# A change to a kernel

A Trainium2 kernel in raw Bass. Each change is traced through the code before it is run; then its result is given, and at the end why.

## The inputs

From the reference program:

~~~python
D_MODEL = 1024
BATCH = 1
SEQ = 512
DEPTH = 2
N_MIXERS = 2
N_MLA_LAYERS = (DEPTH + 1) // 2
N_SWA_LAYERS = DEPTH // 2
N_DENSE_LAYERS = (DEPTH + 1) // 2
N_MOE_LAYERS = DEPTH // 2
MLA_HEADS = 8
MLA_Q_RANK = 256
MLA_KV_RANK = 256
MLA_NOPE_DIM = 128
MLA_ROPE_DIM = 64
MLA_V_DIM = 128
MLA_QK_DIM = MLA_NOPE_DIM + MLA_ROPE_DIM
MLA_DOWN_DIM = MLA_Q_RANK + MLA_KV_RANK + MLA_ROPE_DIM
ROPE_THETA = 10000.0
SWA_Q_HEADS = 16
SWA_KV_HEADS = 4
SWA_GROUP = SWA_Q_HEADS // SWA_KV_HEADS
SWA_HEAD_DIM = 64
SWA_WINDOW = 128
SWA_Q_DIM = SWA_Q_HEADS * SWA_HEAD_DIM
SWA_KV_DIM = SWA_KV_HEADS * SWA_HEAD_DIM
SWA_QKV_DIM = SWA_Q_DIM + 2 * SWA_KV_DIM
BLOCK = 128
FFN_DIM = 2816
N_EXPERTS = 8
TOP_K = 2
EXPERT_DIM = 2048
EPS = 1e-6
NEG_INF = -1e30
kernel_name = "hybrid_mla_swa_moe_encoder"
_drawn_inputs = setup_inputs
def setup_inputs(seed: int = 0) -> dict:
    key = jax.random.key(seed)
    ks = iter(jax.random.split(key, 32))
    def nrm(shape, fan_in):
        return jax.random.normal(next(ks), shape, jnp.float32) * (fan_in ** -0.5)
    def gain(shape):
        return 1.0 + 0.02 * jax.random.normal(next(ks), shape, jnp.float32)
    NA, NS, ND, NM = N_MLA_LAYERS, N_SWA_LAYERS, N_DENSE_LAYERS, N_MOE_LAYERS
    D = D_MODEL
    return {
        "x": jax.random.normal(next(ks), (BATCH, SEQ, D), jnp.float32),
        "mla_norm": gain((NA, D)),
        "mla_w_dqkv": nrm((NA, D, MLA_DOWN_DIM), D),
        "mla_q_norm": gain((NA, MLA_Q_RANK)),
        "mla_w_uq": nrm((NA, MLA_Q_RANK, MLA_HEADS, MLA_QK_DIM), MLA_Q_RANK),
        "mla_kv_norm": gain((NA, MLA_KV_RANK)),
        "mla_w_uk": nrm((NA, MLA_KV_RANK, MLA_HEADS, MLA_NOPE_DIM), MLA_KV_RANK),
        "mla_w_uv": nrm((NA, MLA_KV_RANK, MLA_HEADS, MLA_V_DIM), MLA_KV_RANK),
        "mla_w_o": nrm((NA, MLA_HEADS * MLA_V_DIM, D), MLA_HEADS * MLA_V_DIM),
        "swa_norm": gain((NS, D)),
        "swa_w_qkv": nrm((NS, D, SWA_QKV_DIM), D),
        "swa_sink": 0.5 * jax.random.normal(next(ks), (NS, SWA_Q_HEADS), jnp.float32),
        "swa_w_o": nrm((NS, SWA_Q_DIM, D), SWA_Q_DIM),
        "ffn_norm": gain((ND, D)),
        "ffn_w_gate": nrm((ND, D, FFN_DIM), D),
        "ffn_w_up": nrm((ND, D, FFN_DIM), D),
        "ffn_w_down": nrm((ND, FFN_DIM, D), FFN_DIM),
        "moe_norm": gain((NM, D)),
        "moe_router": nrm((NM, D, N_EXPERTS), D),
        "moe_w_gate": nrm((NM, N_EXPERTS, D, EXPERT_DIM), D),
        "moe_w_up": nrm((NM, N_EXPERTS, D, EXPERT_DIM), D),
        "moe_w_down": nrm((NM, N_EXPERTS, EXPERT_DIM, D), EXPERT_DIM),
        "final_norm": gain((D,)),
    }
def setup_inputs(seed=0):
    import zlib
    import numpy as np
    out = dict(_drawn_inputs(seed))
    spreads = {}
    factors = {'mla_norm': 4.83,
     'mla_q_norm': 5.288,
     'mla_kv_norm': 5.035,
     'final_norm': 8.0,
     'swa_norm': 8.0,
     'swa_sink': 8.0,
     'ffn_norm': 8.0,
     'moe_norm': 6.196}
    for name, (base, spread) in spreads.items():
        noise = np.random.default_rng([zlib.crc32(name.encode()), seed]).standard_normal(out[name].shape)
        drawn = base * np.exp(spread * noise) if base else spread * noise
        out[name] = __import__('jax').numpy.asarray(drawn.astype(out[name].dtype))
    for name, factor in factors.items():
        out[name] = (out[name] * factor).astype(out[name].dtype)
    return out
~~~

## The kernel

This version passes the check below. Parts that the changes do not touch are left out, as marked.

~~~python
from contextlib import ExitStack
import numpy as np
import concourse.bass as bass
from concourse import mybir
F32 = mybir.dt.float32
F32R = mybir.dt.float32r
I32 = mybir.dt.int32
ALU = mybir.AluOpType
ACT = mybir.ActivationFunctionType
AXX = mybir.AxisListType.X
P = 128
S = 512
D = 1024
NT = S // P
KD = D // P
EPS = 1e-6
QR = 256
KVR = 256
NOPE = 128
ROPE = 64
HEADS = 8
QK = NOPE + ROPE
DOWN = QR + KVR + ROPE
MLA_SCALE = QK ** -0.5
KVH = 4
GRP = 4
HD = 64
QH = KVH * GRP
SCALE8 = 8.0
SWA_SCALE = HD ** -0.5
WIN = 128
SPAN = 3 * P
FFN = 2816
NE = 8
ED = 2048
FB = 256
FEW = 32
FFN_STEPS = FFN // FB
MOE_STEPS = ED // FB
FFN_TOTAL = 2 * FFN_STEPS
CAP = S
BASE = 16640
def build_trunk(nc, a, out):
    hn_d = nc.dram_tensor("hn_rows", [S, D], F32, kind="Internal").ap()
    y_d = nc.dram_tensor("expert_rows", [2 * S, D], F32, kind="Internal").ap()
    def at(name, shape, offset, dt=F32):
        return nc.alloc_sbuf_tensor_at(name, shape, dt, offset=offset)
    class Region:
        def __init__(self, start, end):
            self.at, self.end = start, end
# ... lines 51 to 57 left out
    H = fixed("H", [P, NT, D])
    GB = [fixed("gain_a", [P, D]), fixed("gain_b", [P, D])]
    XG = [fixed("rows_a", [P, D]), fixed("rows_b", [P, D])]
    IDN = fixed("identity", [P, P])
    TRI = fixed("earlier", [P, P])
    ONES = fixed("ones", [P, P])
    small = lambda n, w, dt=F32: fixed(n, [P, w], dt)
    SS, SD, RS = small("mean_square", NT), small("std", NT), small("rstd", NT)
    EPSC = small("eps", 1)
    CNT = small("counts", NE + 1, I32)
    LST = small("slot_tokens", NE * NT, I32)
    LSM = small("slot_rows", NE * NT, I32)
    LSG = small("slot_gather", NE * NT, I32)
    G12 = small("gates", 2 * NT)
    AREA = fixed.at
# ... lines 73 to 100 left out
    f_xh = r("xT_hi", [P, KD, 2 * P], F32R)
    f_xl = r("xT_lo", [P, KD, 2 * P], F32R)
# ... lines 103 to 107 left out
    RAW = r.at
    ROUTED = AREA + 4 * KD * S + 2048
# ... lines 110 to 120 left out
    s_xT = at("swa_xT", [P, KD, S], AREA)
    PARTS = (RAW, RAW + 6 * 8192, RAW + 10 * 8192)
# ... lines 123 to 158 left out
    g_val = r("slot_values", [P, 2 * NT, NE * NT])
    g_lf = r("list_f", [P, NE * NT])
    g_cf = r("counts_f", [P, NE + 1])
    r = Region(AREA, 229344)
    y_rows = [r(f"y{i}", [P, 2, D]) for i in range(2)]
    y_out = [r(f"out{i}", [P, D]) for i in range(2)]
    ctx = ExitStack()
    with ctx:
        PS = ctx.enter_context(nc.psum_tensor("PS", [P, 8, 512], F32))
        sem = lambda n: ctx.enter_context(nc.semaphore(n))
# ... lines 169 to 175 left out
        ss_ready, std_ready, xn_ready, xT_tr, xT_ev = (
            sem(n) for n in ("ss_ready", "std_ready", "xn_ready", "xT_tr", "xT_ev"))
# ... lines 178 to 184 left out
        raw_g = [[sem(f"raw_g{i}{j}") for j in range(2)] for i in range(2)]
        raw_d = [sem(f"raw_d{i}") for i in range(2)]
        hi_g, hi_d, lo_g, lo_d = (sem(n) for n in ("hi_g", "hi_d", "lo_g", "lo_d"))
        xu_tr, xhi_ev, xlo_ev, gu_done, sg_done, h_ready, ht_tr, hth_done, htl_done, down_done, out_free = (
            sem(n) for n in ("xu_tr", "xhi_ev", "xlo_ev", "gu_done", "sg_done", "h_ready", "ht_tr",
                             "hth_done", "htl_done", "down_done", "out_free"))
        q_done, q_ev, sv_done, sv_ev, ss_done, st_ready, sm_ready, se_done, sp_ready, st_tr, spt_ev, spv_done, so_ev = (
            sem(n) for n in ("q_done", "q_ev", "sv_done", "sv_ev", "ss_done", "st_ready", "sm_ready", "se_done",
# ... lines 193 to 195 left out
        lg_done, d_ready, e_ready, m_ready, rk_done, cnt_ready, hot_ready, list_done = (
            sem(n) for n in ("lg_done", "d_ready", "e_ready", "m_ready", "rk_done", "cnt_ready", "hot_ready",
                             "list_done"))
        xg_ready = [sem(f"xg_ready{i}") for i in range(2)]
        yo_ready, y_free, y_all, lsg_ready = sem("yo_ready"), sem("y_free"), sem("y_all"), sem("lsg_ready")
# ... lines 201 to 203 left out
        o_st = [sem(f"o_st{i}") for i in range(2)]
        block = ctx.enter_context(nc.Block())
        WIDE = (0, 1, 2, 3)
        U_MOE, S_MOE = 2, FFN_TOTAL
        ONE, TWO, FEWER = (1, False), (2, False), (1, True)
        def shares(kind, k):
            nt, few = kind
            return (k,) if nt == 1 and not few else (k // 2, k // 2)
        def steps(eng, s0, par0, n, step, more):
            assert more or n % 2
            step(s0, par0, 0, True)
            step(s0 + 1, 1 - par0, 1, True)
            with eng.Fori(0, (n - 2) // 2) as j:
                step(s0 + (j * 2 + 2), par0, 2, True)
                step(s0 + (j * 2 + 3), 1 - par0, 2, True)
            if n % 2:
                step(s0 + (n - 1), par0, 2, more)
        def by_count(eng, n, body):
            with eng.If(n > P + FEW):
                body(TWO)
            with eng.Else():
                with eng.If(n > P):
                    body(FEWER)
                with eng.Else():
                    body(ONE)
        @block.sync
        def _(sp):
            def gain(dst, src, s):
                sp.dma_start(dst, src.partition_broadcast(P)).then_inc(s, 16)
# ... lines 233 to 256 left out
            def load_g(s, par, rows):
                for i in range(2):
                    sp.wait_ge(lo_g, s * 2 + (i + 1))
                    sp.dma_start(f_rg[par][i][:, :, :], rows(i)).then_inc(raw_g[par][i], 16)
            def load_d(s, par, down):
                sp.wait_ge(lo_d, s + 1)
                sp.dma_start(f_rd[par][:, :, :], down).then_inc(raw_d[par], 16)
            sp.wait_ge(pv_done, HEADS)
            def ffn_g(s):
                load_g(s, s % 2, lambda i: a["ffn_gu"][s % FFN_STEPS, i])
# ... lines 267 to 295 left out
            sp.wait_ge(wo_add, 4 * NT)
            def expert_gu(e, f):
                return lambda i: a["moe_gu"][bass.ds(e, 1), f, i].rearrange("o p k f -> (o p) k f")
            def expert_loads(e, nxt, sfirst, few):
                for f in range(MOE_STEPS):
                    s = e * MOE_STEPS + (sfirst + f)
                    last = f + 1 == MOE_STEPS
                    if few or f < 1:
                        sp.wait_ge(gu_done, s * 2 + 4)
                    load_g(s + 1, (f + 1) % 2, expert_gu(nxt if last else e, (f + 1) % MOE_STEPS))
                    if few or f < 2:
                        sp.wait_ge(down_done, s + 1)
                    load_d(s, f % 2, a["moe_down"][bass.ds(e, 1), f].rearrange("o p c n -> (o p) c n"))
            def experts(sfirst, turn):
                with sp.Fori(0, NE) as e:
                    nxt = sp.snap((e + 1) % NE, min_val=0, max_val=NE - 1)
                    if turn:
                        expert_loads(e, nxt, sfirst, False)
                    else:
                        n = sp.value_load(CNT[0:1, bass.ds(e, 1)], min_val=0, max_val=CAP)
                        by_count(sp, n, lambda kind: expert_loads(e, nxt, sfirst, kind == FEWER))
            load_g(S_MOE, 0, lambda i: a["moe_gu"][0, 0, i])
            sp.wait_ge(cnt_ready, 1)
            experts(S_MOE, 0)
            most = sp.value_load(CNT[0:1, NE:NE + 1], min_val=0, max_val=CAP)
            with sp.If(most > 2 * P):
# ... lines 322 to 337 left out
        def _(pe):
# ... lines 339 to 341 left out
            def x_transpose(norm, phase, t, banks):
                pe.wait_ge(xn_ready, NT * norm + t + 1)
                for hf in range(2):
                    i = 2 * t + hf
                    if i >= len(banks):
                        pe.wait_ge(xT_ev, 2 * NT * phase + i - len(banks) + 1)
                    for k in range(4):
                        c = 4 * hf + k
                        last = pe.transpose(PS[:, banks[i % len(banks)], k * P:(k + 1) * P],
                                            XG[t % 2][:, c * P:(c + 1) * P], IDN[:, :])
                    last.then_inc(xT_tr, 1)
# ... lines 353 to 442 left out
            def passes(dst, xh, xl, wh, wl, start, stop):
                pe.matmul(dst, xh, wh, start=start, stop=False)
                pe.matmul(dst, xh, wl, start=False, stop=False)
                return pe.matmul(dst, xl, wh, start=False, stop=stop)
            def unit(u, s0, par0, n, kind, source, more, free):
                nt, few = kind
                two = shares(kind, 2)
                four = shares(kind, 4)
                for t in range(nt):
                    source(t)
                    for hf in range(2):
                        if t:
                            pe.wait_ge(xlo_ev, u * 4 + (hf + 1))
                        for k in range(4):
                            c = 4 * hf + k
                            last = pe.transpose(PS[:, 6 + hf, k * P:(k + 1) * P], XG[t][:, c * P:(c + 1) * P],
                                                IDN[:, :])
                        last.then_inc(xu_tr, two[0])
                if few:
                    source(1)
                    pe.wait_ge(xlo_ev, u * 4 + 2)
                    for k in range(KD):
                        last = pe.transpose(PS[:, 6 + k // 4, k % 4 * P:(k % 4 + 1) * P], XG[1][:, k * P:(k + 1) * P],
                                            IDN[:, :])
                    last.then_inc(xu_tr, 2)
                pe.wait_ge(xlo_ev, u * 4 + 4)
                def to_columns(s):
                    for t in range(nt):
                        pe.wait_ge(h_ready, s * 4 + (1 if few else (t + 1) * four[0]))
                        for c in range(2):
                            last = pe.transpose(PS[:, 6 + t, c * P:(c + 1) * P], f_h[t][:, c * P:(c + 1) * P],
                                                IDN[:, :])
                        last.then_inc(ht_tr, two[0])
                def few_to_columns(s):
                    pe.wait_ge(h_ready, s * 4 + 4)
                    for c in range(2):
                        last = pe.transpose(PS[:, 7, c * P:(c + 1) * P], f_h[1][:, c * P:(c + 1) * P], IDN[:, :])
                    last.then_inc(ht_tr, two[0])
                def down(s, par, first, final=False):
                    pe.wait_ge(lo_d, s + 3)
                    if first:
                        free()
                    for t in range(nt):
                        pe.wait_ge(htl_done, s * 2 + (t + 1) * two[0])
                        for n_ in range(2):
                            col = slice(n_ * 512, (n_ + 1) * 512)
                            for c in range(2):
                                last = passes(PS[:, 2 * t + n_, :], f_hh[:, t, c, :], f_hl[:, t, c, :],
                                              f_hd[par][:, c, col], f_ld[par][:, c, col],
                                              first and c == 0, final and c == 1)
                    if few:
                        pe.wait_ge(htl_done, s * 2 + 2)
                        for c in range(2):
                            for j in range(4):
                                last = pe.matmul(PS[FEW * j:FEW * (j + 1), 2, 0:FB], f_hbT[:, c, :],
                                                 f_rd[par][:, c, j * FB:(j + 1) * FB],
                                                 start=first and c == 0, stop=final and c == 1)
                    last.then_inc(down_done, 1)
                def step(s, par, which, nxt):
                    if which:
                        to_columns(s - 1)
                    pe.wait_ge(lo_g, s * 2 + 6)
                    for t in range(nt):
                        tok = slice(t * P, (t + 1) * P)
                        for g in range(2):
                            col = slice(g * FB, (g + 1) * FB)
                            for k in range(KD):
# ... lines 510 to 512 left out
                    if few:
                        if which:
                            few_to_columns(s - 1)
                        for k in range(4):
                            for j in range(4):
                                g, hf = j // 2, j % 2
                                last = pe.matmul(PS[FEW * j:FEW * (j + 1), 5, 0:FB], f_xb[:, 4 * hf + k, :],
# ... lines 520 to 525 left out
                to_columns(s0 + (n - 1))
                if few:
                    few_to_columns(s0 + (n - 1))
                down(s0 + (n - 1), (par0 + n - 1) % 2, False, True)
            for u in range(2):
                def source(t, u=u):
                    pe.wait_ge(xn_ready, NT + 2 * u + t + 1)
                def free(u=u):
                    if u:
                        pe.wait_ge(out_free, u)
                unit(u, u * FFN_STEPS, u * FFN_STEPS % 2, FFN_STEPS, TWO, source, u == 0, free)
            def swa_v(t):
                pe.wait_ge(xT_ev, 2 * NT + 2 * max(t, 1) + 2)
                if t >= 2:
                    pe.wait_ge(sv_ev, t - 1)
                for k in range(KD):
                    last = pe.matmul(PS[:, 6 + t % 2, 0:KVH * HD], s_xT[:, k, t * P:(t + 1) * P],
                                     s_w[2][:, k, KVH * HD:2 * KVH * HD], start=k == 0, stop=k == KD - 1)
                last.then_inc(sv_done, 1)
            for t in range(2):
                x_transpose(2, 1, t, (4, 5, 6, 7))
            pe.wait_ge(ld_sw[2], 32)
            for t in range(2):
                swa_v(t)
# ... lines 550 to 575 left out
            def swa_keys(i):
                return [kt for kt in (i % NT - 1, i % NT, i % NT + 1) if 0 <= kt < NT]
# ... lines 578 to 636 left out
            def expert(e, turn, kind):
                def source(t):
                    pe.wait_ge(xg_ready[t], e * 16 + 16 * (NE * turn + 1))
                def free():
                    pe.wait_ge(yo_ready, e * 2 + (2 * NE * turn + 2))
                unit(e + (U_MOE + NE * turn), e * MOE_STEPS + (S_MOE + turn * NE * MOE_STEPS), 0, MOE_STEPS, kind,
                     source, True, free)
            with pe.Fori(0, NE) as e:
                n = pe.value_load(CNT[0:1, bass.ds(e, 1)], min_val=0, max_val=CAP)
                by_count(pe, n, lambda kind: expert(e, 0, kind))
# ... lines 647 to 651 left out
        def _(act):
            def copy(dst, src):
                return act.activation(dst, src, ACT.Copy)
            def std(norm, t):
                act.wait_ge(ss_ready, NT * norm + t + 1)
                act.activation(SD[:, t:t + 1], SS[:, t:t + 1], ACT.Sqrt, bias=EPSC[:, :]).then_inc(std_ready, 1)
            def x_evict(phase, xT, t, banks):
                for hf in range(2):
                    act.wait_ge(xT_tr, 2 * NT * phase + 2 * t + hf + 1)
                    copy(xT[:, 4 * hf:4 * hf + 4, t * P:(t + 1) * P],
                         PS[:, banks[(2 * t + hf) % len(banks)], :].rearrange("p (k q) -> p k q", k=4)).then_inc(xT_ev, 1)
# ... lines 663 to 712 left out
            def hi_gu(s, par):
                for i in range(2):
                    act.wait_ge(raw_g[par][i], s * 8 + (16 - 8 * par))
                    act.wait_ge(gu_done, s * 2 + 2)
                    copy(f_hg[par][:, 4 * i:4 * i + 2, :], f_rg[par][i][:, 0:2, :])
                    copy(f_hg[par][:, 4 * i + 2:4 * i + 4, :], f_rg[par][i][:, 2:4, :]).then_inc(hi_g, 1)
            def unit(u, s0, par0, n, kind, more, behind_x=None):
                nt, few = kind
                two, four = shares(kind, 2), shares(kind, 4)
                for q in range(2 * nt):
                    t, hf = q // 2, q % 2
                    act.wait_ge(xu_tr, u * 4 + (q + 1) * two[0])
                    copy(f_xh[:, 4 * hf:4 * hf + 4, t * P:(t + 1) * P],
                         PS[:, 6 + hf, :].rearrange("p (k q) -> p k q", k=4))\
                        .then_inc(xhi_ev, two[0] + (2 if few and q else 0))
                if behind_x:
                    behind_x()
                def hidden_T(s):
                    for t in range(nt):
                        act.wait_ge(ht_tr, s * 2 + (t + 1) * two[0])
                        copy(f_hh[:, t, :, :], PS[:, 6 + t, 0:2 * P].rearrange("p (c q) -> p c q", c=2))\
                            .then_inc(hth_done, 2 if few else two[0])
                def step(s, par, which, nxt):
                    if which:
                        hidden_T(s - 1)
                    if nxt:
                        hi_gu(s + 1, 1 - par)
                    for t in range(nt):
                        act.wait_ge(gu_done, s * 2 + (4 + (t + 1) * two[0]))
                        act.activation(f_sg[t][:, :], PS[:, 4 + t, 0:FB], ACT.Silu)\
                            .then_inc(sg_done, 1 if few else four[0])
                    if few:
                        act.wait_ge(gu_done, s * 2 + 6)
                        copy(f_cb[0:FEW, :], PS[FEW:2 * FEW, 5, 0:FB])
                        copy(f_cb[2 * FEW:3 * FEW, :], PS[3 * FEW:P, 5, 0:FB]).then_inc(sg_done, 1)
                    act.wait_ge(raw_d[par], s * 8 + (16 - 8 * par))
                    act.wait_ge(down_done, s + 1)
                    copy(f_hd[par][:, 0, :], f_rd[par][:, 0, :])
                    if few:
                        act.wait_ge(h_ready, s * 4 + 2)
                        act.activation(f_sb, f_gb[:, 0:FB], ACT.Silu).then_inc(sg_done, 2)
                    copy(f_hd[par][:, 1, :], f_rd[par][:, 1, :]).then_inc(hi_d, 1)
                steps(act, s0, par0, n, step, more)
                hidden_T(s0 + (n - 1))
            hi_gu(0, 0)
            for t in range(NT):
                std(1, t)
            for u in range(2):
                unit(u, u * FFN_STEPS, u * FFN_STEPS % 2, FFN_STEPS, TWO, u == 0,
                     (lambda: [std(2, t) for t in range(2)]) if u else None)
            def swa_v_evict(t):
                act.wait_ge(sv_done, t + 1)
                copy(s_v[:, t, :], PS[:, 6 + t % 2, 0:KVH * HD]).then_inc(sv_ev, 1)
            for t in range(2):
                x_evict(1, s_xT, t, (4, 5, 6, 7))
            for t in range(2, NT):
                std(2, t)
            for t in range(2):
# ... lines 771 to 818 left out
            def expert(e, turn, kind):
                u = e + (U_MOE + NE * turn)
                s0 = e * MOE_STEPS + (S_MOE + turn * NE * MOE_STEPS)
                unit(u, s0, 0, MOE_STEPS, kind, True)
                act.wait_ge(down_done, s0 + (MOE_STEPS + 2))
                nt, few = kind
                act.wait_ge(y_free, e + (NE * turn + 1))
                for t in range(nt):
                    for n_ in range(2):
                        last = copy(GB[1 - t][:, n_ * 512:(n_ + 1) * 512], PS[:, 2 * t + n_, :])
                    last.then_inc(yo_ready, shares(kind, 2)[0])
                if few:
                    for j in range(4):
                        last = copy(GB[0][0:FEW, j * FB:(j + 1) * FB], PS[FEW * j:FEW * (j + 1), 2, 0:FB])
                    last.then_inc(yo_ready, 1)
            act.sem_inc(yo_ready, 2)
            with act.Fori(0, NE) as e:
                n = act.value_load(CNT[0:1, bass.ds(e, 1)], min_val=0, max_val=CAP)
                by_count(act, n, lambda kind: expert(e, 0, kind))
            most = act.value_load(CNT[0:1, NE:NE + 1], min_val=0, max_val=CAP)
# ... lines 839 to 844 left out
        def _(dve):
# ... lines 846 to 848 left out
            def link(ins):
                count[0] += 1
                ins.then_inc(chain, 1)
                dve.wait_ge(chain, count[0])
            tt, ts, stt = dve.tensor_tensor, dve.tensor_scalar, dve.scalar_tensor_tensor
            def mean_square(t, squares=None):
                if squares is None:
                    squares = PS[:, 4:6, :].rearrange("p b n -> p (b n)")
                dve.tensor_tensor_reduce(out=squares, in0=H[:, t, :], in1=H[:, t, :],
                                         scale=1.0 / D, scalar=0.0, op0=ALU.mult, op1=ALU.add,
                                         accum_out=SS[:, t:t + 1]).then_inc(ss_ready, 1)
            def rstd(norm, t):
                dve.wait_ge(std_ready, NT * norm + t + 1)
                link(dve.reciprocal(RS[:, t:t + 1], SD[:, t:t + 1]))
            def rows(t, gain_, dst=None):
                return stt((dst or XG[t % 2])[:, :], H[:, t, :], RS[:, t:t + 1], gain_[:, :], ALU.mult, ALU.mult)
# ... lines 865 to 917 left out
            def add_projection(phase, norm, then):
                for t in range(NT):
                    for n_ in range(2):
                        i, c = 2 * t + n_, slice(n_ * 512, (n_ + 1) * 512)
                        dve.wait_ge(wo_done, 2 * NT * phase + i + 1)
                        tt(H[:, t, c], H[:, t, c], PS[:, i % 4, :], ALU.add).then_inc(wo_add, 1)
                    dve.wait_ge(wo_add, 2 * NT * phase + 2 * t + 2)
                    if t:
                        dve.wait_ge(ss_ready, NT * norm + t)
                    mean_square(t)
                    rstd(norm, t)
                    then(t)
            def lo_part(dst, src, hi):
                return tt(dst, src, hi.bitcast(F32), ALU.subtract)
            def lo_gu(s, par):
                for i in range(2):
                    dve.wait_ge(hi_g, s * 2 + (i + 1))
                    for j in range(2):
                        k = slice(4 * i + 2 * j, 4 * i + 2 * j + 2)
                        last = lo_part(f_lg[par][:, k, :], f_rg[par][i][:, 2 * j:2 * j + 2, :], f_hg[par][:, k, :])
                    last.then_inc(lo_g, 1)
            def unit(u, s0, par0, n, kind, more, behind_x=None):
                nt, few = kind
                two, four = shares(kind, 2), shares(kind, 4)
                for q in range(2 * nt):
                    t, hf = q // 2, q % 2
                    dve.wait_ge(xhi_ev, u * 4 + (q + 1) * two[0])
                    k, tok = slice(4 * hf, 4 * hf + 4), slice(t * P, (t + 1) * P)
                    lo_part(f_xl[:, k, tok], PS[:, 6 + hf, :].rearrange("p (k q) -> p k q", k=4),
                            f_xh[:, k, tok]).then_inc(xlo_ev, two[0])
                if few:
                    dve.wait_ge(xu_tr, u * 4 + 4)
                    for hf in range(2):
                        dve.tensor_copy(f_xb[:, 4 * hf:4 * hf + 4, :],
                                        PS[:, 6 + hf, :].rearrange("p (k q) -> p k q", k=4)[:, :, 0:FEW])\
                            .then_inc(xlo_ev, 1)
                if behind_x:
                    behind_x()
                def hidden_T(s):
                    for t in range(nt):
                        dve.wait_ge(hth_done, s * 2 + (t + 1) * two[0])
                        lo_part(f_hl[:, t, :, :], PS[:, 6 + t, 0:2 * P].rearrange("p (c q) -> p c q", c=2),
                                f_hh[:, t, :, :]).then_inc(htl_done, two[0])
                def few_hidden_T(s):
                    dve.wait_ge(ht_tr, s * 2 + 2)
                    dve.tensor_copy(f_hbT[:, :, :], PS[:, 7, 0:2 * P].rearrange("p (c q) -> p c q", c=2)[:, :, 0:FEW])\
                        .then_inc(htl_done, 1)
                def step(s, par, which, nxt):
                    if which:
                        hidden_T(s - 1)
                    if nxt:
                        lo_gu(s + 1, 1 - par)
                    if few and which:
                        few_hidden_T(s - 1)
                    for t in range(nt):
                        dve.wait_ge(sg_done, s * 4 + (1 if few else (t + 1) * four[0]))
                        tt(f_h[t][:, :], f_sg[t][:, :], PS[:, 4 + t, FB:2 * FB], ALU.mult)\
                            .then_inc(h_ready, 1 if few else four[0])
                    if few:
                        dve.wait_ge(sg_done, s * 4 + 2)
                        tt(f_gb[:, 0:FB], PS[0:FEW, 5, 0:FB], f_cb[0:FEW, :], ALU.add)
                        tt(f_gb[:, FB:2 * FB], PS[2 * FEW:3 * FEW, 5, 0:FB], f_cb[2 * FEW:3 * FEW, :], ALU.add)\
                            .then_inc(h_ready, 1)
                    dve.wait_ge(hi_d, s + 1)
                    lo_part(f_ld[par][:, 0, :], f_rd[par][:, 0, :], f_hd[par][:, 0, :])
                    if few:
                        dve.wait_ge(sg_done, s * 4 + 4)
                        tt(f_hb, f_sb, f_gb[:, FB:2 * FB], ALU.mult).then_inc(h_ready, 2)
                    lo_part(f_ld[par][:, 1, :], f_rd[par][:, 1, :], f_hd[par][:, 1, :]).then_inc(lo_d, 1)
                steps(dve, s0, par0, n, step, more)
                hidden_T(s0 + (n - 1))
                if few:
                    few_hidden_T(s0 + (n - 1))
            lo_gu(0, 0)
            dve.wait_ge(gain_b, 16)
            def ffn_rows(t):
                rows(t, GB[1]).then_inc(xn_ready, 1)
            def swa_rows(t):
                rstd(2, t)
                if t >= 2:
                    dve.wait_ge(xT_tr, 2 * NT + 2 * (t - 1))
                rows(t, GB[0]).then_inc(xn_ready, 1)
            def swa_square(t):
                if t:
                    dve.wait_ge(ss_ready, NT * 2 + t)
                mean_square(t, GB[1][:, :])
            def swa_rows_early():
                dve.wait_ge(out_free, 1)
                dve.wait_ge(xu_tr, 8)
                dve.wait_ge(ld_gain, 32)
                for t in range(2):
                    swa_square(t)
                for t in range(2):
                    swa_rows(t)
            add_projection(0, 1, lambda t: ffn_rows(t) if t < 2 else None)
            for u in range(2):
                if u:
                    for t in range(2):
                        dve.wait_ge(xu_tr, 2 * t + 2)
                        ffn_rows(2 + t)
                unit(u, u * FFN_STEPS, u * FFN_STEPS % 2, FFN_STEPS, TWO, u == 0, swa_rows_early if u else None)
                dve.wait_ge(down_done, 2 + (u + 1) * FFN_STEPS)
                for t in range(2 * u, 2 * u + 2):
                    for n_ in range(2):
# ... lines 1022 to 1121 left out
            link(dve.tensor_copy(LST[:, :], g_lf[:, :]))
            link(ts(LSM[:, :], LST[:, :], 2 * S - 1, None, ALU.min))
            ts(LSG[:, :], LSM[:, :], 1, None, ALU.arith_shift_right).then_inc(lsg_ready, 1)
            lo_gu(S_MOE, 0)
            def expert(e, turn, kind):
                unit(e + (U_MOE + NE * turn), e * MOE_STEPS + (S_MOE + turn * NE * MOE_STEPS), 0, MOE_STEPS, kind, True)
            with dve.Fori(0, NE) as e:
                n = dve.value_load(CNT[0:1, bass.ds(e, 1)], min_val=0, max_val=CAP)
                by_count(dve, n, lambda kind: expert(e, 0, kind))
# ... lines 1131 to 1157 left out
        def _(pool):
# ... lines 1159 to 1169 left out
            pool.wait_ge(lsg_ready, 1)
            for i in range(2):
                pool.wait_ge(hn_st[i], 16 * NT // 2)
            def gather(k):
                e, turn = k % NE, k // NE
                pool.wait_ge(xu_tr, 4 * (U_MOE + k))
                for t in range(2):
                    if k:
                        pool.wait_ge(xg_ready[t], 16 * k)
                    j = NT * e + 2 * turn + t
                    pool.indirect_dma_start(out=XG[t][:, :], out_offset=None, in_=hn_d,
                                            in_offset=offset(LSG[:, j:j + 1])).then_inc(xg_ready[t], 16)
            def scatter(k):
                e, turn = k % NE, k // NE
                pool.wait_ge(yo_ready, 2 * k + 4)
                for t in range(2):
                    j = NT * e + 2 * turn + t
                    pool.indirect_dma_start(out=y_d, out_offset=offset(LST[:, j:j + 1]), in_=GB[1 - t][:, :],
                                            in_offset=None, bounds_check=2 * S - 1, oob_is_err=False)\
                        .then_inc(y_st[t], 16)
                for t in range(2):
                    pool.wait_ge(y_st[t], 16 * (k + 1))
                pool.sem_inc(y_free, 1)
            def experts(turn):
                gather(NE * turn)
                for e in range(NE):
                    if e + 1 < NE:
                        gather(NE * turn + e + 1)
                    scatter(NE * turn + e)
            pool.sem_inc(y_free, 1)
            experts(0)
            most = pool.value_load(CNT[0:1, NE:NE + 1], min_val=0, max_val=CAP)
# ... lines 1202 to 1232 left out
    def down(w, blocks):
        w = np.asarray(w)
        return w.reshape(w.shape[0], blocks, 2, P, D).transpose(0, 1, 3, 2, 4)
# ... lines 1236 to 1245 left out
def kernel(**inputs):
# ... lines 1247 to 1250 left out
    for name, x in {**laid_out(inputs), **constants()}.items():
        arrays[f"in_{name}"] = x
        args[name] = nc.dram_tensor(f"in_{name}", x.shape, mybir.dt.from_np(x.dtype), kind="ExternalInput").ap()
    out = nc.dram_tensor("out", (1, S, D), F32, kind="ExternalOutput").ap()
# ... lines 1255 to 1258 left out
~~~

## The check

Each version is built for the chip and then run in the instruction-level simulator with its race detector on. The run must end, and the outputs must be finite and agree with the reference within bounds. A version can fail by a data race, a semaphore race, a deadlock, NaN or inf, wrong values, a read of memory that it has not written, or a refusal by the build. The simulator fills memory that was never written with NaN and refuses most reads of bytes that still belong to an earlier tile.

## Change 1, to the kernel above

~~~diff
--- before.py
+++ after.py
@@ -159,7 +159,7 @@
     g_val = r("slot_values", [P, 2 * NT, NE * NT])
     g_lf = r("list_f", [P, NE * NT])
     g_cf = r("counts_f", [P, NE + 1])
-    r = Region(AREA, 229344)
+    r = Region(RAW + 14 * 8192, 229344)
     y_rows = [r(f"y{i}", [P, 2, D]) for i in range(2)]
     y_out = [r(f"out{i}", [P, D]) for i in range(2)]
     ctx = ExitStack()
@@ -185,8 +185,9 @@
         raw_g = [[sem(f"raw_g{i}{j}") for j in range(2)] for i in range(2)]
         raw_d = [sem(f"raw_d{i}") for i in range(2)]
         hi_g, hi_d, lo_g, lo_d = (sem(n) for n in ("hi_g", "hi_d", "lo_g", "lo_d"))
-        xu_tr, xhi_ev, xlo_ev, gu_done, sg_done, h_ready, ht_tr, hth_done, htl_done, down_done, out_free = (
-            sem(n) for n in ("xu_tr", "xhi_ev", "xlo_ev", "gu_done", "sg_done", "h_ready", "ht_tr",
+        xu_tr, xhi_ev, xlo_ev = ([sem(f"{n}{t}") for t in range(2)] for n in ("xu_tr", "xhi_ev", "xlo_ev"))
+        gu_done, sg_done, h_ready, ht_tr, hth_done, htl_done, down_done, out_free = (
+            sem(n) for n in ("gu_done", "sg_done", "h_ready", "ht_tr",
                              "hth_done", "htl_done", "down_done", "out_free"))
         q_done, q_ev, sv_done, sv_ev, ss_done, st_ready, sm_ready, se_done, sp_ready, st_tr, spt_ev, spv_done, so_ev = (
             sem(n) for n in ("q_done", "q_ev", "sv_done", "sv_ev", "ss_done", "st_ready", "sm_ready", "se_done",
@@ -204,6 +205,7 @@
         o_st = [sem(f"o_st{i}") for i in range(2)]
         block = ctx.enter_context(nc.Block())
         WIDE = (0, 1, 2, 3)
+        X_BANKS = ((4, 5), (6, 7))
         U_MOE, S_MOE = 2, FFN_TOTAL
         ONE, TWO, FEWER = (1, False), (2, False), (1, True)
         def shares(kind, k):
@@ -296,17 +298,37 @@
             sp.wait_ge(wo_add, 4 * NT)
             def expert_gu(e, f):
                 return lambda i: a["moe_gu"][bass.ds(e, 1), f, i].rearrange("o p k f -> (o p) k f")
+            def expert_down(e, f):
+                return a["moe_down"][bass.ds(e, 1), f].rearrange("o p c n -> (o p) c n")
             def expert_loads(e, nxt, sfirst, few):
                 for f in range(MOE_STEPS):
                     s = e * MOE_STEPS + (sfirst + f)
-                    last = f + 1 == MOE_STEPS
-                    if few or f < 1:
-                        sp.wait_ge(gu_done, s * 2 + 4)
-                    load_g(s + 1, (f + 1) % 2, expert_gu(nxt if last else e, (f + 1) % MOE_STEPS))
-                    if few or f < 2:
-                        sp.wait_ge(down_done, s + 1)
-                    load_d(s, f % 2, a["moe_down"][bass.ds(e, 1), f].rearrange("o p c n -> (o p) c n"))
+                    def loads():
+                        if few:
+                            sp.wait_ge(gu_done, s * 2 + 6)
+                        over = f + 2 >= MOE_STEPS
+                        load_g(s + 2, f % 2, expert_gu(nxt if over else e, (f + 2) % MOE_STEPS))
+                    def loads_down():
+                        if few or f == 0:
+                            sp.wait_ge(down_done, s + 2)
+                        over = f + 1 == MOE_STEPS
+                        load_d(s + 1, (f + 1) % 2, expert_down(nxt if over else e, (f + 1) % MOE_STEPS))
+                    if f + 1 < MOE_STEPS:
+                        loads()
+                        loads_down()
+                    else:
+                        with sp.If(e < NE - 1):
+                            loads()
+                            loads_down()
+            def second_loads(s):
+                sp.wait_ge(gu_done, s * 2 + 4)
+                load_g(s + 1, 1, lambda i: a["moe_gu"][0, 1, i])
+                sp.wait_ge(down_done, s + 1)
+                load_d(s, 0, a["moe_down"][0, 0])
             def experts(sfirst, turn):
+                second_loads(sfirst)
+                if turn == 0:
+                    sp.wait_ge(cnt_ready, 1)
                 with sp.Fori(0, NE) as e:
                     nxt = sp.snap((e + 1) % NE, min_val=0, max_val=NE - 1)
                     if turn:
@@ -315,7 +337,6 @@
                         n = sp.value_load(CNT[0:1, bass.ds(e, 1)], min_val=0, max_val=CAP)
                         by_count(sp, n, lambda kind: expert_loads(e, nxt, sfirst, kind == FEWER))
             load_g(S_MOE, 0, lambda i: a["moe_gu"][0, 0, i])
-            sp.wait_ge(cnt_ready, 1)
             experts(S_MOE, 0)
             most = sp.value_load(CNT[0:1, NE:NE + 1], min_val=0, max_val=CAP)
             with sp.If(most > 2 * P):
@@ -444,28 +465,24 @@
                 pe.matmul(dst, xh, wh, start=start, stop=False)
                 pe.matmul(dst, xh, wl, start=False, stop=False)
                 return pe.matmul(dst, xl, wh, start=False, stop=stop)
-            def unit(u, s0, par0, n, kind, source, more, free):
+            def unit_x(t, banks=None):
+                for hf in range(2):
+                    for k in range(4):
+                        c = 4 * hf + k
+                        last = pe.transpose(PS[:, (banks or X_BANKS[t])[hf], k * P:(k + 1) * P],
+                                            XG[t][:, c * P:(c + 1) * P], IDN[:, :])
+                    last.then_inc(xu_tr[t], 1)
+            def unit(u, s0, par0, n, kind, source, more, free, before_last, b_behind_a=False):
                 nt, few = kind
                 two = shares(kind, 2)
                 four = shares(kind, 4)
-                for t in range(nt):
-                    source(t)
-                    for hf in range(2):
-                        if t:
-                            pe.wait_ge(xlo_ev, u * 4 + (hf + 1))
-                        for k in range(4):
-                            c = 4 * hf + k
-                            last = pe.transpose(PS[:, 6 + hf, k * P:(k + 1) * P], XG[t][:, c * P:(c + 1) * P],
-                                                IDN[:, :])
-                        last.then_inc(xu_tr, two[0])
-                if few:
+                if nt == 2 or few:
                     source(1)
-                    pe.wait_ge(xlo_ev, u * 4 + 2)
-                    for k in range(KD):
-                        last = pe.transpose(PS[:, 6 + k // 4, k % 4 * P:(k % 4 + 1) * P], XG[1][:, k * P:(k + 1) * P],
-                                            IDN[:, :])
-                    last.then_inc(xu_tr, 2)
-                pe.wait_ge(xlo_ev, u * 4 + 4)
+                    if b_behind_a:
+                        pe.wait_ge(xlo_ev[0], u * 2 + 2)
+                    unit_x(1)
+                else:
+                    pe.sem_inc(xu_tr[1], 2)
                 def to_columns(s):
                     for t in range(nt):
                         pe.wait_ge(h_ready, s * 4 + (1 if few else (t + 1) * four[0]))
@@ -503,6 +520,8 @@
                         to_columns(s - 1)
                     pe.wait_ge(lo_g, s * 2 + 6)
                     for t in range(nt):
+                        if which == 0:
+                            pe.wait_ge(xlo_ev[t], u * 2 + 2)
                         tok = slice(t * P, (t + 1) * P)
                         for g in range(2):
                             col = slice(g * FB, (g + 1) * FB)
@@ -513,6 +532,8 @@
                     if few:
                         if which:
                             few_to_columns(s - 1)
+                        else:
+                            pe.wait_ge(xlo_ev[1], u * 2 + 2)
                         for k in range(4):
                             for j in range(4):
                                 g, hf = j // 2, j % 2
@@ -526,14 +547,21 @@
                 to_columns(s0 + (n - 1))
                 if few:
                     few_to_columns(s0 + (n - 1))
+                before_last()
                 down(s0 + (n - 1), (par0 + n - 1) % 2, False, True)
+            def ffn_x():
+                pe.wait_ge(xn_ready, NT + 3)
+                unit_x(0)
+            pe.wait_ge(xn_ready, NT + 1)
+            unit_x(0, (6, 7))
             for u in range(2):
                 def source(t, u=u):
                     pe.wait_ge(xn_ready, NT + 2 * u + t + 1)
                 def free(u=u):
                     if u:
                         pe.wait_ge(out_free, u)
-                unit(u, u * FFN_STEPS, u * FFN_STEPS % 2, FFN_STEPS, TWO, source, u == 0, free)
+                unit(u, u * FFN_STEPS, u * FFN_STEPS % 2, FFN_STEPS, TWO, source, u == 0, free,
+                     (lambda: x_transpose(2, 1, 0, (4, 5, 6, 7))) if u else ffn_x, u == 0)
             def swa_v(t):
                 pe.wait_ge(xT_ev, 2 * NT + 2 * max(t, 1) + 2)
                 if t >= 2:
@@ -542,8 +570,7 @@
                     last = pe.matmul(PS[:, 6 + t % 2, 0:KVH * HD], s_xT[:, k, t * P:(t + 1) * P],
                                      s_w[2][:, k, KVH * HD:2 * KVH * HD], start=k == 0, stop=k == KD - 1)
                 last.then_inc(sv_done, 1)
-            for t in range(2):
-                x_transpose(2, 1, t, (4, 5, 6, 7))
+            x_transpose(2, 1, 1, (4, 5, 6, 7))
             pe.wait_ge(ld_sw[2], 32)
             for t in range(2):
                 swa_v(t)
@@ -639,8 +666,13 @@
                     pe.wait_ge(xg_ready[t], e * 16 + 16 * (NE * turn + 1))
                 def free():
                     pe.wait_ge(yo_ready, e * 2 + (2 * NE * turn + 2))
+                def next_x():
+                    pe.wait_ge(xg_ready[0], e * 16 + 16 * (NE * turn + 2))
+                    unit_x(0)
                 unit(e + (U_MOE + NE * turn), e * MOE_STEPS + (S_MOE + turn * NE * MOE_STEPS), 0, MOE_STEPS, kind,
-                     source, True, free)
+                     source, True, free, next_x)
+            pe.wait_ge(xg_ready[0], 16)
+            unit_x(0)
             with pe.Fori(0, NE) as e:
                 n = pe.value_load(CNT[0:1, bass.ds(e, 1)], min_val=0, max_val=CAP)
                 by_count(pe, n, lambda kind: expert(e, 0, kind))
@@ -716,15 +748,19 @@
                     act.wait_ge(gu_done, s * 2 + 2)
                     copy(f_hg[par][:, 4 * i:4 * i + 2, :], f_rg[par][i][:, 0:2, :])
                     copy(f_hg[par][:, 4 * i + 2:4 * i + 4, :], f_rg[par][i][:, 2:4, :]).then_inc(hi_g, 1)
-            def unit(u, s0, par0, n, kind, more, behind_x=None):
+            def unit_x_high(u, t, banks=None):
+                for hf in range(2):
+                    act.wait_ge(xu_tr[t], u * 2 + (hf + 1))
+                    copy(f_xh[:, 4 * hf:4 * hf + 4, t * P:(t + 1) * P],
+                         PS[:, (banks or X_BANKS[t])[hf], :].rearrange("p (k q) -> p k q", k=4))\
+                        .then_inc(xhi_ev[t], 1)
+            def unit(u, s0, par0, n, kind, more, before_last, behind_x=None):
                 nt, few = kind
                 two, four = shares(kind, 2), shares(kind, 4)
-                for q in range(2 * nt):
-                    t, hf = q // 2, q % 2
-                    act.wait_ge(xu_tr, u * 4 + (q + 1) * two[0])
-                    copy(f_xh[:, 4 * hf:4 * hf + 4, t * P:(t + 1) * P],
-                         PS[:, 6 + hf, :].rearrange("p (k q) -> p k q", k=4))\
-                        .then_inc(xhi_ev, two[0] + (2 if few and q else 0))
+                if nt == 2:
+                    unit_x_high(u, 1)
+                else:
+                    act.sem_inc(xhi_ev[1], 2)
                 if behind_x:
                     behind_x()
                 def hidden_T(s):
@@ -754,17 +790,19 @@
                     copy(f_hd[par][:, 1, :], f_rd[par][:, 1, :]).then_inc(hi_d, 1)
                 steps(act, s0, par0, n, step, more)
                 hidden_T(s0 + (n - 1))
+                before_last()
             hi_gu(0, 0)
             for t in range(NT):
                 std(1, t)
+            unit_x_high(0, 0, (6, 7))
             for u in range(2):
                 unit(u, u * FFN_STEPS, u * FFN_STEPS % 2, FFN_STEPS, TWO, u == 0,
+                     (lambda: x_evict(1, s_xT, 0, (4, 5, 6, 7))) if u else lambda: unit_x_high(1, 0),
                      (lambda: [std(2, t) for t in range(2)]) if u else None)
             def swa_v_evict(t):
                 act.wait_ge(sv_done, t + 1)
                 copy(s_v[:, t, :], PS[:, 6 + t % 2, 0:KVH * HD]).then_inc(sv_ev, 1)
-            for t in range(2):
-                x_evict(1, s_xT, t, (4, 5, 6, 7))
+            x_evict(1, s_xT, 1, (4, 5, 6, 7))
             for t in range(2, NT):
                 std(2, t)
             for t in range(2):
@@ -819,7 +857,7 @@
             def expert(e, turn, kind):
                 u = e + (U_MOE + NE * turn)
                 s0 = e * MOE_STEPS + (S_MOE + turn * NE * MOE_STEPS)
-                unit(u, s0, 0, MOE_STEPS, kind, True)
+                unit(u, s0, 0, MOE_STEPS, kind, True, lambda: unit_x_high(u + 1, 0))
                 act.wait_ge(down_done, s0 + (MOE_STEPS + 2))
                 nt, few = kind
                 act.wait_ge(y_free, e + (NE * turn + 1))
@@ -832,6 +870,7 @@
                         last = copy(GB[0][0:FEW, j * FB:(j + 1) * FB], PS[FEW * j:FEW * (j + 1), 2, 0:FB])
                     last.then_inc(yo_ready, 1)
             act.sem_inc(yo_ready, 2)
+            unit_x_high(U_MOE, 0)
             with act.Fori(0, NE) as e:
                 n = act.value_load(CNT[0:1, bass.ds(e, 1)], min_val=0, max_val=CAP)
                 by_count(act, n, lambda kind: expert(e, 0, kind))
@@ -936,21 +975,25 @@
                         k = slice(4 * i + 2 * j, 4 * i + 2 * j + 2)
                         last = lo_part(f_lg[par][:, k, :], f_rg[par][i][:, 2 * j:2 * j + 2, :], f_hg[par][:, k, :])
                     last.then_inc(lo_g, 1)
-            def unit(u, s0, par0, n, kind, more, behind_x=None):
+            def unit_x_low(u, t, banks=None):
+                for hf in range(2):
+                    dve.wait_ge(xhi_ev[t], u * 2 + (hf + 1))
+                    k, tok = slice(4 * hf, 4 * hf + 4), slice(t * P, (t + 1) * P)
+                    lo_part(f_xl[:, k, tok], PS[:, (banks or X_BANKS[t])[hf], :].rearrange("p (k q) -> p k q", k=4),
+                            f_xh[:, k, tok]).then_inc(xlo_ev[t], 1)
+            def unit(u, s0, par0, n, kind, more, before_last, behind_x=None):
                 nt, few = kind
                 two, four = shares(kind, 2), shares(kind, 4)
-                for q in range(2 * nt):
-                    t, hf = q // 2, q % 2
-                    dve.wait_ge(xhi_ev, u * 4 + (q + 1) * two[0])
-                    k, tok = slice(4 * hf, 4 * hf + 4), slice(t * P, (t + 1) * P)
-                    lo_part(f_xl[:, k, tok], PS[:, 6 + hf, :].rearrange("p (k q) -> p k q", k=4),
-                            f_xh[:, k, tok]).then_inc(xlo_ev, two[0])
-                if few:
-                    dve.wait_ge(xu_tr, u * 4 + 4)
+                if nt == 2:
+                    unit_x_low(u, 1)
+                elif few:
+                    dve.wait_ge(xu_tr[1], u * 2 + 2)
                     for hf in range(2):
                         dve.tensor_copy(f_xb[:, 4 * hf:4 * hf + 4, :],
                                         PS[:, 6 + hf, :].rearrange("p (k q) -> p k q", k=4)[:, :, 0:FEW])\
-                            .then_inc(xlo_ev, 1)
+                            .then_inc(xlo_ev[1], 1)
+                else:
+                    dve.sem_inc(xlo_ev[1], 2)
                 if behind_x:
                     behind_x()
                 def hidden_T(s):
@@ -988,6 +1031,7 @@
                 hidden_T(s0 + (n - 1))
                 if few:
                     few_hidden_T(s0 + (n - 1))
+                before_last()
             lo_gu(0, 0)
             dve.wait_ge(gain_b, 16)
             def ffn_rows(t):
@@ -1003,19 +1047,21 @@
                 mean_square(t, GB[1][:, :])
             def swa_rows_early():
                 dve.wait_ge(out_free, 1)
-                dve.wait_ge(xu_tr, 8)
+                dve.wait_ge(xu_tr[1], 4)
                 dve.wait_ge(ld_gain, 32)
                 for t in range(2):
                     swa_square(t)
                 for t in range(2):
                     swa_rows(t)
             add_projection(0, 1, lambda t: ffn_rows(t) if t < 2 else None)
+            def ffn_rows_late():
+                for t in range(2):
+                    dve.wait_ge(xu_tr[t], 2)
+                    ffn_rows(2 + t)
+            unit_x_low(0, 0, (6, 7))
             for u in range(2):
-                if u:
-                    for t in range(2):
-                        dve.wait_ge(xu_tr, 2 * t + 2)
-                        ffn_rows(2 + t)
-                unit(u, u * FFN_STEPS, u * FFN_STEPS % 2, FFN_STEPS, TWO, u == 0, swa_rows_early if u else None)
+                unit(u, u * FFN_STEPS, u * FFN_STEPS % 2, FFN_STEPS, TWO, u == 0,
+                     (lambda: None) if u else lambda: unit_x_low(1, 0), swa_rows_early if u else ffn_rows_late)
                 dve.wait_ge(down_done, 2 + (u + 1) * FFN_STEPS)
                 for t in range(2 * u, 2 * u + 2):
                     for n_ in range(2):
@@ -1122,9 +1168,12 @@
             link(dve.tensor_copy(LST[:, :], g_lf[:, :]))
             link(ts(LSM[:, :], LST[:, :], 2 * S - 1, None, ALU.min))
             ts(LSG[:, :], LSM[:, :], 1, None, ALU.arith_shift_right).then_inc(lsg_ready, 1)
+            unit_x_low(U_MOE, 0)
             lo_gu(S_MOE, 0)
             def expert(e, turn, kind):
-                unit(e + (U_MOE + NE * turn), e * MOE_STEPS + (S_MOE + turn * NE * MOE_STEPS), 0, MOE_STEPS, kind, True)
+                u = e + (U_MOE + NE * turn)
+                unit(u, e * MOE_STEPS + (S_MOE + turn * NE * MOE_STEPS), 0, MOE_STEPS, kind, True,
+                     lambda: unit_x_low(u + 1, 0))
             with dve.Fori(0, NE) as e:
                 n = dve.value_load(CNT[0:1, bass.ds(e, 1)], min_val=0, max_val=CAP)
                 by_count(dve, n, lambda kind: expert(e, 0, kind))
@@ -1170,15 +1219,14 @@
             pool.wait_ge(lsg_ready, 1)
             for i in range(2):
                 pool.wait_ge(hn_st[i], 16 * NT // 2)
-            def gather(k):
-                e, turn = k % NE, k // NE
-                pool.wait_ge(xu_tr, 4 * (U_MOE + k))
-                for t in range(2):
-                    if k:
-                        pool.wait_ge(xg_ready[t], 16 * k)
-                    j = NT * e + 2 * turn + t
-                    pool.indirect_dma_start(out=XG[t][:, :], out_offset=None, in_=hn_d,
-                                            in_offset=offset(LSG[:, j:j + 1])).then_inc(xg_ready[t], 16)
+            def gather(k, t):
+                e, turn = k % NE, min(k // NE, 1)
+                pool.wait_ge(xu_tr[t], 2 * (U_MOE + k))
+                if k:
+                    pool.wait_ge(xg_ready[t], 16 * k)
+                j = NT * e + 2 * turn + t
+                pool.indirect_dma_start(out=XG[t][:, :], out_offset=None, in_=hn_d,
+                                        in_offset=offset(LSG[:, j:j + 1])).then_inc(xg_ready[t], 16)
             def scatter(k):
                 e, turn = k % NE, k // NE
                 pool.wait_ge(yo_ready, 2 * k + 4)
@@ -1191,11 +1239,14 @@
                     pool.wait_ge(y_st[t], 16 * (k + 1))
                 pool.sem_inc(y_free, 1)
             def experts(turn):
-                gather(NE * turn)
-                for e in range(NE):
-                    if e + 1 < NE:
-                        gather(NE * turn + e + 1)
-                    scatter(NE * turn + e)
+                if turn == 0:
+                    gather(0, 0)
+                gather(NE * turn, 1)
+                for k in range(NE * turn, NE * turn + NE):
+                    gather(k + 1, 0)
+                    if (k + 1) % NE:
+                        gather(k + 1, 1)
+                    scatter(k)
             pool.sem_inc(y_free, 1)
             experts(0)
             most = pool.value_load(CNT[0:1, NE:NE + 1], min_val=0, max_val=CAP)
~~~

### Trace

1. Hunks in order.
 - `r = Region(RAW + 14 * 8192, 229344)` moves `y_rows` and `y_out` (24576 bytes).
 - `xu_tr`, `xhi_ev` and `xlo_ev` become pairs, one semaphore per token tile.
 - `X_BANKS` is added: tile 0 in banks 4,5 and tile 1 in banks 6,7.
 - SP: `expert_loads` runs one step further ahead, `second_loads` is new, and the `cnt_ready` wait moves behind it.
 - PE: `unit_x`, `before_last`, `ffn_x` and `next_x`; per-tile `xlo_ev` waits in step 0; one SWA transpose moves before the last `down`.
 - ACT and DVE: `unit_x_high` and `unit_x_low`, with calls for the next unit; `x_evict` of tile 0 moves into unit 1; `ffn_rows_late` moves into unit 0.
 - Pool: `gather(k, t)` per tile, with one extra `gather(NE, 0)`.

2. Counting bases. PE waits `lo_g` at 2s+6 for step s, so `lo_gu(s)` ends at 2s+6. ACT waits `gu_done` at 2s+6 for both tiles, so step s ends there. PE waits `lo_d` at s+3. Down s ends `down_done` at s+3, which matches `down_done, s0 + (MOE_STEPS + 2)` for the last step, s0+7.

3. SP loads. `load_g(s + 2, f % 2, ...)` overwrites the raw buffer of step s. Inside it, `lo_g` must reach 2(s+2)+i+1 = 2s+5+i, which is part i of `lo_gu(s)`. The few path also reads raw weights on PE and adds `gu_done, s * 2 + 6`, step s done. Is the removed `f < 1` wait missed? Step s now always belongs to the same expert, so `few` decides alone.
 `load_d(s + 1, ...)` overwrites the buffer of s-1. At f=0 that belongs to the previous expert, and `f == 0` waits `down_done` s+2, which is down s-1. At f=1 it is this expert's own. Closed.

4. SP trips. `second_loads(22)` waits `gu_done` 48 (step 21) and `down_done` 23 (down 20), then loads g 23 and d 22. Expert 0, f=0 loads g 24 and d 23; f=6 loads g 30, which is `nxt` step 0; f=7 loads g 31 and d 30. For e=7, f=7 is skipped, while f=6 has already loaded g 86, which ACT's last `hi_gu(s + 1, 1 - par)` needs. A second turn would call `second_loads(86)` for g 87 and d 86, so nothing is loaded twice or missed.
 Cycle in the few path: g s+2 waits gate/up s, whose input g s was issued earlier. d s+1 waits down s-1, whose d s-1 was issued two trips before. No cycle.

5. Loads before `cnt_ready`: could `f_rg[1]` and `f_rd[0]` cover routing scratch? SP has passed `wo_add, 4 * NT`, so the SWA weights are dead. The region of the routing scratch is in left-out lines. `ROUTED` is AREA+18432, and the already-early `load_g(S_MOE, 0, ...)` writes at the start of the raw buffers. The printed lines show no overlap; this stays a residual doubt. `CNT` itself is still loaded after `cnt_ready`.

6. Banks 4,5 reused in `next_x` and `ffn_x`. The writer is `unit_x(0)` after `to_columns` of the last step. Do ACT or DVE still read gate/up there? `to_columns` waits `h_ready` for every tile, and DVE's product follows ACT's Silu through `sg_done`. In the few kind, `few_to_columns` waits `h_ready` s*4+4, behind the bank 5 reads. Closed. In the other direction, step 0 of the next unit writes bank 4 only after `pe.wait_ge(xlo_ev[t], u * 2 + 2)` for tile 0, both halves; bank 5 follows it on PE. The Trainium skill's PSUM page makes a same-bank overlap of two engines an error, and these waits separate them.

7. Banks 6,7. `unit_x(1)` follows the previous unit's last `down`, which waited `htl_done` for each tile and for the few part, so the hidden transposes are consumed. At step 1 `to_columns` writes 6 and 7; PE has by then waited `xlo_ev[1]` at 2u+2 in the TWO and FEWER kinds, and the ONE kind puts no x there. Unit 0 puts tile 0 in (6,7), and tile 1 waits `xlo_ev[0]` 2 through `b_behind_a`. Closed.

8. Overwriting `f_xh` and `f_xl` early. `unit_x_high(u + 1, 0)` waits `xu_tr[0]`, raised by transposes that PE issues after the last gate/up. The Trainium skill's TensorE page states that matmuls complete in program order, a transpose being a matmul, so the last reads are done. `f_xl` follows `xhi_ev[0]`. Closed.

9. `x_evict(1, s_xT, 0, ...)` now runs before FFN's last down. `s_xT` is 16384 bytes at AREA; `f_xh` and `f_xl` are 8192 each. Does it touch `f_hh` or `f_hl`, still read by that down? The start of the f region is left out. If `f_xh` starts it at AREA, the overlap is exactly `f_xh` and `f_xl`, both dead by `xT_tr`. Not refuted, not fully printed.

10. FFN rows. `ffn_rows_late` waits `xu_tr[t]` 2 before writing `XG[t]`, and raises `xn_ready` to NT+3 and NT+4, which `ffn_x` and `source(1)` wait for. `swa_rows_early` waits only `xu_tr[1]` 4: is `XG[0]` free? PE transposed tile 0 of unit 1 earlier, and completion is in order. `GB[1]` is overwritten by the squares only after all FFN rows. `x_transpose(2, 1, 0, ...)` waits `xn_ready` 9, given by DVE before its steps, with ACT's `std(2, t)` in `behind_x`. No cycle.

11. Pool. `gather(k, t)` waits `xu_tr[t]` 2(2+k): units 0 to k+1 transposed, so from k=1 on `XG[t]` is free. k=0: 4, and there the `lsg_ready` and `hn_st` waits in front free `XG[t]`. k=1: 6, tile 0 of unit 2. k=8: 20, with `turn` = 1 and j = 2, a valid column of 32; its rows are clamped to at most 511. Cycle: expert k's `next_x` needs gather (k+1, 0), which stands behind scatter k-1. That needs ACT's evict of expert k-1, which precedes ACT's expert k. Closed. `gather(8, 1)` belongs to turn 1 alone.

12. Bare increments. In ONE, PE adds 2 to `xu_tr[1]`, ACT to `xhi_ev[1]` and DVE to `xlo_ev[1]`; FEWER uses only ACT's. Could one overtake an earlier instruction's increment, since a sequencer increment is not a completion signal? Each engine has, within the previous unit, passed waits downstream of those earlier increments (PE waited `xlo_ev[1]`, then `htl_done`). Each semaphore has one incrementing engine. Totals remain 2 per unit. Closed.

13. `y_rows` move. The trailing `unit_x_high`/`unit_x_low` for unit u+1 write `f_xh`/`f_xl`, below RAW, possibly after the last down; the new place lies clear of them. Whatever weight buffers sit there were last written before that down, whose end precedes the evict and scatter. The exact gate on the y loads is left out. Growth ends at RAW+139264; six raw buffers, four hi and lo gate-up buffers of twice that size and three hi and lo down buffers make 17*8192 = 139264 from RAW, if laid consecutively, so space is not raised.

14. Weighing. No printed line gives a certain fault. The riskiest new access is the early transpose into banks 4,5, closed by the `h_ready` waits in front and the `xlo_ev[0]` wait behind. The remaining risk is in left-out layout (steps 5 and 9). The forecast is a pass.

Verdict before the run: it passes the check (chance of passing: 78 in 100).

### Result

The version passed the check.

## Why change 1 passed

A near version failed with a data race:

~~~text
RaceCondition: Single-core race (core 0)
WRITE(y0_183) without proper synchronization with prior op READ(xT_hi_101) which is DVE instruction #1431, but this WRITE is only synchronized with DVE instructions through #1430. The current op is SDMA packets on HWDGE queue of SP (qSPDynamicHW) engines 0,1,2,3,4,5,6,7,8,9,10,11,12,13,14,15 (#299 on engine 0).
Prior Instruction I-9949 : DVE TensorTensor wait:S[xhi_ev0]>=R[DVE_tmp_9946] out=[dt.float32r@xT_lo_102_set:[[2048, 128], [256, 4], [1, 128]]] in=[dt.float32@PS_set+2048:[[4096, 128], [1, 512]], dt.float32@xT_hi_101_set:[[2048, 128], [256, 4], [1, 128]]] op=AluOpType.subtract  update:S[xlo_ev0]++1
[cut]
~~~

From that version to this one:

~~~diff
--- before.py
+++ after.py
@@ -160,5 +160,5 @@
     g_lf = r("list_f", [P, NE * NT])
     g_cf = r("counts_f", [P, NE + 1])
-    r = Region(AREA, 229344)
+    r = Region(RAW + 14 * 8192, 229344)
     y_rows = [r(f"y{i}", [P, 2, D]) for i in range(2)]
     y_out = [r(f"out{i}", [P, D]) for i in range(2)]
~~~

The likeliest break was the final-stage buffers. Change 1 makes the last expert of a turn prepare an x that follows it: `before_last` runs `unit_x_low(u + 1, 0)` on DVE, which reads `f_xh` and writes `f_xl`. For the last expert this work belongs to no expert of that turn, and nothing printed makes SP's y loads wait for it.

The near version kept `r = Region(AREA, 229344)`. Its message names the pair: SP's DMA writing `y0_183` against DVE instruction #1431, the subtract that reads `xT_hi_101`, writes `xT_lo_102` and raises `xlo_ev0`. The write was ordered only through #1430. So y0 overlapped `xT_hi`.

`r = Region(RAW + 14 * 8192, 229344)` removes the shared bytes. `RAW = r.at` is taken after `f_xh` and `f_xl` are allocated in the same region, so both end at or below RAW, while `y_rows` and `y_out` start 114688 bytes above it.

In the kernel before the change AREA was safe from this access: every x subtraction came at the head of its own unit, and PE waited `xlo_ev` for it before that unit's matmuls.

The rule, from the message, is that a DMA write needs an ordering with every earlier read of those bytes.

On a chip. No chip run of this version is shown, and a pass in the simulator leaves that open.

The trace in hindsight. The forecast was right. Step 13 decided it: it saw the trailing `unit_x_high`/`unit_x_low` outliving the last down and the new place lying clear. Step 14 ranked the early transpose into banks 4,5 as riskiest instead; the near run shows the y buffers were a real hazard.

Step 12's phrase "FEWER uses only ACT's" holds: PE's `sem_inc` is under the else of `nt == 2 or few`, DVE's under the else of `elif few`, ACT's under `nt` not 2.

Steps 5 and 9 rested on left-out layout, step 13 on left-out weight buffers and an unseen gate; the pass settles these doubts for the simulator only.

To carry over. When work for a following unit is moved ahead of a unit's end, check the last trip: its extra reads and writes may outlive the waits that let a later phase reuse the same SBUF bytes.
